# A change to a kernel

A Trainium2 kernel in Tile. Each change is traced through the code before it is run; then its result is given, and at the end why.

## The inputs

From the reference program:

~~~python
D_MODEL = 1024
BATCH = 1
SEQ = 512
DEPTH = 2
NUM_MIXERS = 4
RMS_EPS = 1e-6
ROPE_THETA = 500000.0
ATTN_BLOCK = 128
SSM_D_INNER = 2 * D_MODEL
SSM_HEAD_DIM = 64
SSM_N_HEADS = SSM_D_INNER // SSM_HEAD_DIM
SSM_D_STATE = 128
SSM_N_GROUPS = 8
SSM_CONV = 4
SSM_CHUNK = 128
SSM_BC_DIM = SSM_N_GROUPS * SSM_D_STATE
SSM_CONV_DIM = SSM_D_INNER + 2 * SSM_BC_DIM
SSM_IN_COLS = SSM_D_INNER + SSM_CONV_DIM + SSM_N_HEADS
SSM_DT_MIN = 0.001
SSM_DT_MAX = 0.1
MLA_N_HEADS = 16
MLA_Q_LORA = 3 * D_MODEL // 8
MLA_KV_LORA = D_MODEL // 4
MLA_NOPE_DIM = 128
MLA_ROPE_DIM = 64
MLA_V_DIM = 128
MLA_QK_DIM = MLA_NOPE_DIM + MLA_ROPE_DIM
MLA_WIDTH = MLA_N_HEADS * MLA_V_DIM
MLA_IN_COLS = MLA_Q_LORA + MLA_KV_LORA + MLA_ROPE_DIM + MLA_WIDTH
FOX_N_HEADS = 16
FOX_HEAD_DIM = 128
FOX_WIDTH = FOX_N_HEADS * FOX_HEAD_DIM
FOX_IN_COLS = 3 * FOX_WIDTH + FOX_N_HEADS + FOX_WIDTH
FOX_F_BIAS_MEAN = 3.0
DIL_CONFIGS = ((128, 1), (512, 4), (2048, 16))
DIL_N_HEADS = 8
~~~

The reference program's inputs, by name, type and shape:

~~~text
x: float32 [1, 512, 1024]
norm_w: float32 [2, 1024]
final_norm_w: float32 [1024]
ssm_in_w: float32 [1, 1024, 6176]
ssm_conv_w: float32 [1, 4, 4096]
ssm_conv_b: float32 [1, 4096]
ssm_dt_bias: float32 [1, 32]
ssm_A_log: float32 [1, 32]
ssm_D: float32 [1, 32]
ssm_norm_w: float32 [1, 2048]
ssm_out_w: float32 [1, 2048, 1024]
mla_in_w: float32 [1, 1024, 2752]
mla_q_norm_w: float32 [1, 384]
mla_kv_norm_w: float32 [1, 256]
mla_uq_w: float32 [1, 384, 3072]
mla_ukv_w: float32 [1, 256, 4096]
mla_out_w: float32 [1, 2048, 1024]
fox_in_w: float32 [0, 1024, 8208]
fox_f_bias: float32 [0, 16]
fox_out_w: float32 [0, 2048, 1024]
dil_in_w: float32 [0, 1024, 10240]
dil_out_w: float32 [0, 1024, 1024]
~~~

## The kernel

This version passes the check below. Parts that the changes do not touch are left out, as marked.

~~~python
# ... lines 1 to 3 stand in the diff
import concourse.bass as bass
import concourse.tile as tile
from concourse import mybir
F32 = mybir.dt.float32
F32R = mybir.dt.float32r
AF = mybir.ActivationFunctionType
ALU = mybir.AluOpType
P = 128
T = 512
D = 1024
KD = D // P
NCH = T // P
EPS = 1e-6
NG = 8
NH = 32
MH = 16
QL, KVL = 384, 256
SCALE = 192.0 ** -0.5
C_CW, C_CB, C_NW0, C_NW1, C_FW, C_SNW, C_D, C_QW, C_KW = 0, 128, 160, 168, 176, 184, 200, 216, 219
C_N = 221
K_ID, K_TRIU, K_SLOW, K_ONES, K_MASK, K_COS, K_SIN = 0, 128, 256, 384, 512, 1024, 1536
# ... lines 25 to 31 stand in the diff
        self.n = 0
    def nm(self, s):
        self.n += 1
        return f"{s}_{self.n}"
    def build(self):
        tc, nc, ctx = self.tc, self.nc, self.ctx
# ... lines 38 to 45 stand in the diff
        self.res = pool("res", 8)
        self.dram = pool("dram", 1, space=bass.MemoryType.DRAM)
        const = self.const
        self.xs = []
# ... lines 50 to 57 stand in the diff
        self.ones = self.con[:, K_ONES:K_ONES + P]
        self.phase, self.group, self.before, self.head = "", [], [], None
        self.wq = []
        self.wpos = self.wload = 0
        self.wraws = []
        self.wready = {}
# ... lines 64 to 71 stand in the diff
            self.wq.append(("w", U_M1 + i))
        self.wq += [("w", U_MZ + i) for i in range(4)] + [("ua", 0), ("ub", 0), ("uc", 0), ("w", U_MZ + 4)]
        out = [("w", U_OUT1 + i) for i in range(16)]
        for h in range(14):
            j = h // 2 + 1
            self.wq += [("ua", j)] if h % 2 == 0 else [("ub", j), ("uc", j)]
            if h < 11:
                self.wq.append(("w", U_MZ + 5 + h))
        self.wq += out
        with tc.tile_pool(name="ps_s", bufs=1, space=bass.MemoryType.PSUM) as ps, \
                tc.tile_pool(name="ssm", bufs=2) as wk:
            self.ps, self.wk = ps, wk
            self.ssm()
        with tc.tile_pool(name="ps_m", bufs=1, space=bass.MemoryType.PSUM) as ps, \
                tc.tile_pool(name="mla", bufs=2) as wk:
# ... lines 87 to 93 left out
    def E(self, out, in_, func, **k):
        if self.phase != "E":
            pre = self.nc.scalar.preload_act_table_set("natural_log_exp_and_others")
            self.link(pre, self.group)
            self.phase, self.group, self.head = "E", [pre], pre
        i = self.nc.scalar.activation(out, in_, func, **k)
        self.link(i, [self.head])
        self.group.append(i)
        return i
    def S(self, out, in_, **k):
        if self.phase != "S":
            self.before = self.group
            self.phase, self.group = "S", []
        i = self.nc.scalar.activation(out, in_, AF.Silu, **k)
# ... lines 108 to 121 stand in the diff
        return self.wready.pop(key)
    def prefetch(self, want):
        while self.wload < min(want + 1, len(self.wq)):
            self.wraws.append(self.load_weight(*self.wq[self.wload]))
            self.wload += 1
        while self.wpos < min(want, len(self.wq)):
            self.wready[self.wq[self.wpos]] = self.split_weight(self.wraws.pop(0), 2 if self.wpos == 0 else 1)
            self.wpos += 1
    def load_weight(self, kind, idx):
        n = {"w": 1024, "ua": 1024, "ub": 640, "uc": 512}[kind]
        raw = self.wraw.tile([P, n], F32, tag="raw", name=self.nm("raw"))
        parts = 2 if self.wload == 0 else 1
        for i in range(parts):
            s = slice(i * n // parts, (i + 1) * n // parts)
            self.nc.sync.dma_start(raw[:, s], self.t[kind][idx, :, s])
        return raw
    def split_weight(self, raw, parts):
        nc = self.nc
        n = raw.shape[1]
        hi = self.whi.tile([P, n], F32R, tag="hi", name=self.nm("whi"))
        lo = self.wlo.tile([P, n], F32R, tag="lo", name=self.nm("wlo"))
        for i in range(parts):
            s = slice(i * n // parts, (i + 1) * n // parts)
            nc.scalar.copy(hi[:, s], raw[:, s])
            nc.vector.tensor_tensor(lo[:, s], raw[:, s], hi[:, s].bitcast(F32), op=ALU.subtract)
# ... lines 147 to 165 stand in the diff
    def split(self, src, tagp, pool, n=T, tag=None):
        nc = self.nc
        hi = pool.tile([P, n], F32R, tag=tagp + "h", name=self.nm(tagp + "h"))
        lo = pool.tile([P, n], F32R, tag=tagp + "l", name=self.nm(tagp + "l"))
        nc.scalar.copy(hi[:], src)
        nc.vector.tensor_tensor(lo[:], src, hi[:].bitcast(F32), op=ALU.subtract)
        return hi, lo
    def rstd_of(self, pssum, n):
# ... lines 174 to 177 left out
        self.E(r0[:], pssum, AF.Ln, scale=1.0 / n)
        self.E(r0[:], r0[:], AF.Exp, scale=-0.5)
# ... lines 180 to 191 left out
    def sumsq(self, tiles, n, pstag):
        nc = self.nc
        acc = None
        for x in tiles:
            sq = self.nrm.tile([P, T], F32, tag="sq", name=self.nm("sq"), bufs=1)
            nc.scalar.activation(sq[:], x, AF.Square)
            if acc is None:
                acc = self.nrm.tile([P, T], F32, tag="sqa", name=self.nm("sqa"))
# ... lines 200 to 202 left out
        hi = self.nrm.tile([P, T], F32R, tag="r0", name=self.nm("sqh"))
        lo = self.nrm.tile([P, T], F32R, tag="rt", name=self.nm("sql"))
        nc.scalar.copy(hi[:], acc[:])
        nc.vector.tensor_tensor(lo[:], acc[:], hi[:].bitcast(F32), op=ALU.subtract)
        ps = self.ps.tile([P, T], F32, tag=pstag, name=self.nm("pssq"), bufs=self.bufs[pstag])
# ... lines 208 to 210 left out
    def ssm(self):
        tc, nc, t, wk = self.tc, self.nc, self.t, self.wk
        self.epst = {}
        self.st = {}
        self.bufs = {"aux": 3, "yd": 1, "yo": 1, "mm": 3}
        aux = lambda: self.ps.tile([P, T], F32, tag="aux", name=self.nm("aux"), bufs=3)
        col = lambda i: self.cols[:, i:i + 1]
# ... lines 218 to 220 left out
            x = self.res.tile([P, T], F32, tag="res", name=self.nm("x"))
# ... lines 222 to 227 left out
        wdt = wk.tile([P, KD, NH], F32, name="wdt", bufs=1)
        nc.sync.dma_start(wdt[:], t["wdt"])
        nc.sync.dma_start(self.con[:], t["con"][:, :K_MASK])
        nc.sync.dma_start(self.rows[:], t["rows"])
        self.onesr = self.const.tile([P, P], F32R, name="onesr")
        nc.vector.tensor_copy(self.onesr[:], self.ones)
        vh, vl = [], []
        for k in range(KD):
            a = self.o16.tile([P, T], F32R, tag="o", name=self.nm("vh"))
            b = self.o16.tile([P, T], F32R, tag="o", name=self.nm("vl"))
            nc.scalar.activation(a[:], self.xs[k][:], AF.Copy, scale=col(C_NW0 + k))
            nc.vector.scalar_tensor_tensor(b[:], self.xs[k][:], col(C_NW0 + k), a[:].bitcast(F32), op0=ALU.mult,
                                           op1=ALU.subtract)
            vh.append(a)
            vl.append(b)
# ... lines 243 to 290 stand in the diff
        for k in range(8):
# ... lines 292 to 309 stand in the diff
        for i in (0, 2):
            nc.scalar.copy(w4[:, :, i, :], wdt[:])
            nc.vector.tensor_tensor(w4[:, :, i + 1, :], wdt[:], w4[:, :, i, :].bitcast(F32), op=ALU.subtract)
        ps = aux()
        for k in range(KD):
            lhs = w4[:, k].rearrange("p a b -> p (a b)")
            nc.tensor.matmul(ps[:], lhs, vh[k][:], start=k == 0, stop=False)
# ... lines 317 to 333 stand in the diff
        z3 = z[:].rearrange("p (c h) -> p c h", c=NCH)
        v.tensor_tensor(z3, d1[:, :, 0, :], d1[:, :, 1, :], op=ALU.add)
        v.tensor_tensor(z3, z3, self.rows[:, None, 0:NH].to_broadcast(sh), op=ALU.add)
        e = small("de")
# ... lines 338 to 341 left out
        self.E(e[:], e[:], AF.Exp, scale=-1.0)
        v.tensor_scalar(y[:], e[:], 2.0, None, op0=ALU.add)
        v.reciprocal(y[:], y[:])
        v.tensor_tensor(y[:], y[:], e[:], op=ALU.mult)
        v.tensor_tensor(e[:], y[:], y[:], op=ALU.mult)
        v.tensor_scalar(q[:], e[:], 2.0 / 15, 2.0 / 13, op0=ALU.mult, op1=ALU.add)
        for n in (11, 9, 7, 5, 3, 1):
            v.tensor_tensor(q[:], q[:], e[:], op=ALU.mult)
            v.tensor_scalar(q[:], q[:], 2.0 / n, None, op0=ALU.add)
        v.tensor_tensor(q[:], q[:], y[:], op=ALU.mult)
        v.scalar_tensor_tensor(dt[:], z[:], 0.0, q[:], op0=ALU.max, op1=ALU.add)
        self.dt = dt
        nea = small("nea", NH)
        self.E(nea[:], self.rows[:, NH:2 * NH], AF.Exp)
        a4 = wk.tile([P, NCH, 4, NH], F32, name="a4", tag="u", bufs=2)
        for i in range(4):
            v.scalar_tensor_tensor(a4[:, :, i, :], dt[:].rearrange("p (c h) -> p c h", c=NCH), -1.0,
# ... lines 359 to 366 stand in the diff
                             start=True, stop=True)
        acT = wk.tile([P, T], F32, name="acT", tag="u", bufs=2)
        eac = wk.tile([P, T], F32, name="eac", tag="u2", bufs=1)
        nc.vector.tensor_copy(acT[:], pa[:])
        self.E(eac[:], acT[:], AF.Exp)
        self.ac_d = self.dram.tile([NH, T], F32, name="ac_d")
# ... lines 373 to 380 stand in the diff
        self.ac = small("ac")
        v.tensor_copy(self.ac[:].rearrange("p (c h) -> p c h", c=NCH),
                      pq[:].rearrange("p (c a h) -> p c a h", c=NCH, a=4)[:, :, 0, :])
        pd = aux()
# ... lines 385 to 387 left out
        self.E(de[:], pd[:, :2 * P], AF.Exp)
        self.dend = de[:, :P]
        self.dtot = de[:, P:]
# ... lines 391 to 425 stand in the diff
            self.S(o[:], o[:])
    def lexp(self, g):
        nc, wk, v = self.nc, self.wk, self.nc.vector
        ac3 = self.ac[:].rearrange("p (c h) -> p c h", c=NCH)
        Ls = []
        for h in range(4):
            hh = 4 * g + h
            L = wk.tile([P, T], F32, tag="L", name=self.nm("L"), bufs=4)
            nc.sync.dma_start(L[:], self.ac_d[hh:hh + 1, :].to_broadcast([P, T]))
            for c in range(NCH):
                s = slice(c * P, (c + 1) * P)
                v.tensor_scalar(L[:, s], L[:, s], ac3[:, c, hh:hh + 1], 0.0, op0=ALU.subtract, op1=ALU.min)
# ... lines 438 to 526 stand in the diff
        for j, y in enumerate(ys):
            self.nc.vector.scalar_tensor_tensor(y[:], y[:], self.cols[:, C_SNW + 2 * g + j:C_SNW + 2 * g + j + 1], r[:],
                                                op0=ALU.mult, op1=ALU.mult)
        return ys
    def bank(self, name):
        return self.ps.tile([P, T], F32, tag="b", name=self.nm(name), bufs=8)
    def mla(self):
        tc, nc, t, wk = self.tc, self.nc, self.t, self.wk
        v = nc.vector
        self.bufs = {"b": 8}
        col = lambda i: self.cols[:, i:i + 1]
        con = wk.tile([P, K_N - K_MASK], F32, name="con2", bufs=1)
        nc.sync.dma_start(con[:], t["con"][:, K_MASK:])
        self.mask, self.cosT, self.sinT = con[:, 0:T], con[:, T:2 * T], con[:, 2 * T:3 * T]
        hd = self.dram.tile([NCH, P, D], F32, name="hd")
        vh, vl = [], []
        for k in range(KD):
            h = self.h[k]
            a = self.act.tile([P, T], F32R, tag="ah", name=self.nm("vh"))
# ... lines 546 to 552 left out
        for i in range(6):
# ... lines 554 to 559 left out
            if i >= 2:
                c = i - 2
                for n in range(2):
                    pt = self.bank("pt")
# ... lines 564 to 581 left out
        lo, hi = slice(0, 64), slice(64, 128)
        zt = []
        F = [{} for _ in range(8)]
        def zgemm(i):
            w = self.weight("w", U_MZ + i)
            ps = self.bank("mm")
            yield from self.gemm(ps[:], w, vh, vl, KD)
            z = self.o16.tile([P, T], F32, tag="o", name=self.nm("z"))
            v.tensor_tensor(z[:], ps[:], r1[:], op=ALU.mult)
            zt.append(z)
            yield 8 * 0.216
# ... lines 593 to 595 left out
        def front_a(j):
# ... lines 597 to 600 left out
            raw = wk.tile([P, T], F32, tag="rraw", name=self.nm("rraw"), bufs=1)
# ... lines 602 to 619 left out
        def front_b(j):
# ... lines 621 to 632 left out
            for half in range(2):
                ps = self.bank("mm")
                for c2 in range(2):
                    c = 2 * half + c2
                    s = slice(c * P, (c + 1) * P)
                    seq = []
                    for k in range(2):
                        wc = slice(k * 256, k * 256 + 256)
                        seq += [(kh[k][:, s], wh[:, wc]), (kh[k][:, s], wl[:, wc]), (kl[k][:, s], wh[:, wc])]
                    for i, (a, b) in enumerate(seq):
                        nc.tensor.matmul(ps[:, c2 * 256:(c2 + 1) * 256], a, b, start=i == 0, stop=i == 5)
                va = wk.tile([P, T], F32R, tag="va", name=self.nm("va"), bufs=3)
                vb = wk.tile([P, T], F32R, tag="vb", name=self.nm("vb"), bufs=3)
                nc.scalar.copy(va[:], ps[:])
                v.tensor_tensor(vb[:], ps[:], va[:].bitcast(F32), op=ALU.subtract)
# ... lines 648 to 707 stand in the diff
        self.hh = []
        hd2 = hd
        def out0():
            yield from self.out_tok(zt, 0, hd2)
        def norm(tiles, n, cw):
            pss = self.sumsq([x[:] for x in tiles], n, "b")
            r = self.rstd_of(pss, n)
            hs, ls = [], []
            for i, x in enumerate(tiles):
                v.scalar_tensor_tensor(x[:], x[:], col(cw + i), r[:], op0=ALU.mult, op1=ALU.mult)
                a = wk.tile([P, T], F32R, tag="ch", name=self.nm("ch"), bufs=5)
                b = wk.tile([P, T], F32R, tag="cl", name=self.nm("cl"), bufs=5)
                nc.scalar.copy(a[:], x[:])
                v.tensor_tensor(b[:], x[:], a[:].bitcast(F32), op=ALU.subtract)
# ... lines 722 to 724 left out
        outg = out0()
        self.run(zgemm(0))
        qh, ql = norm(cq[:3], QL, C_QW)
        self.run(zgemm(1))
        kh, kl = norm(cq[3:5], KVL, C_KW)
        self.run(zgemm(2))
        kr = rope(cq[5])
        k1 = wk.tile([P, T], F32R, name="k1", bufs=1)
        k2 = wk.tile([P, T], F32R, name="k2", bufs=1)
        lo, hi = slice(0, 64), slice(64, 128)
        nc.scalar.copy(k1[lo, :], kr[lo, :])
        nc.scalar.copy(k2[hi, :], kr[hi, :])
        v.tensor_tensor(k2[lo, :], kr[lo, :], k1[lo, :].bitcast(F32), op=ALU.subtract)
        v.tensor_tensor(k1[hi, :], kr[hi, :], k2[hi, :].bitcast(F32), op=ALU.subtract)
        self.run(zgemm(3))
# ... lines 740 to 746 stand in the diff
            feed, cost = [], 0.0
            j = h // 2 + 1
            if h < 14:
                feed.append(front_a(j) if h % 2 == 0 else front_b(j))
                cost += 5.2 if h % 2 == 0 else 5.9
# ... lines 752 to 762 stand in the diff
        hs, ls = [], []
        for k in range(8):
            a, b = self.split(o[8 * half + k][:], "a", self.act)
            hs.append(a)
# ... lines 767 to 773 stand in the diff
        else:
            self.fw = [wk.tile([P, T], F32, tag=g, name=self.nm("fw"), bufs=1) for g in ("rraw", "rsw")]
            for n in range(2):
                nc.sync.dma_start(self.fw[n][:], t["fw"][:, n * T:(n + 1) * T])
            ss = [wk.tile([P, 8], F32, name=f"ss{c}", bufs=1) for c in range(NCH)]
            e = wk.tile([P, 1], F32, name="epsd", bufs=1)
            v.memset(e[:], EPS)
        def step(ps, c, w, n, ks, start, stop):
            hi, lo = w
            s = slice(c * P, (c + 1) * P)
            seq = []
            for q, k in enumerate(ks):
                m = slice(q * T, (q + 1) * T)
                seq += [(hs[k][:, s], hi[:, m]), (ls[k][:, s], hi[:, m]), (hs[k][:, s], lo[:, m])]
            for i, (a, b) in enumerate(seq):
                nc.tensor.matmul(ps[:], a, b, start=start and i == 0, stop=stop and i == 5)
        def done(ps, c, n):
# ... lines 791 to 795 left out
            st = ss[c]
# ... lines 797 to 811 left out
        for n in range(2):
            ps = [self.bank("ot") for _ in range(NCH)]
            base = U_OUT1 + 8 * half + 4 * n
            last = half == 1 and n == 1
            for u in range(2 if last else 4):
                w = self.weight("w", base + u)
                for c in range(NCH):
                    step(ps[c], c, w, n, (2 * u, 2 * u + 1), u == 0, u == 3)
                    yield 1.3
                    if u == 3:
                        done(ps[c], c, n)
            if last:
                w2, w3 = self.weight("w", base + 2), self.weight("w", base + 3)
                for c in range(NCH):
                    step(ps[c], c, w2, n, (4, 5), False, False)
                    step(ps[c], c, w3, n, (6, 7), False, True)
# ... lines 828 to 834 stand in the diff
    con = np.zeros((P, K_N), np.float32)
    con[:, K_ID:K_ID + P] = np.eye(P)
    con[:, K_TRIU:K_TRIU + P] = i[:, None] <= i[None, :]
# ... lines 838 to 846 left out
def _layout(x, norm_w, final_norm_w, ssm_in_w, ssm_conv_w, ssm_conv_b, ssm_dt_bias, ssm_A_log, ssm_D,
# ... lines 848 to 865 left out
    flat = lambda v: v.reshape(8, P, -1)
# ... lines 867 to 874 left out
    cols = np.concatenate([cw, c(ssm_conv_b[0]), c(norm_w[0]), c(norm_w[1]), c(final_norm_w), c(ssm_norm_w[0]),
# ... lines 876 to 878 left out
    wdt = win[:, 6144:].reshape(KD, P, NH).transpose(1, 0, 2)
# ... lines 880 to 896 left out
~~~

## The check

Each version is built for the chip and then run in the instruction-level simulator with its race detector on. The run must end, and the outputs must be finite and agree with the reference within bounds. A version can fail by a data race, a semaphore race, a deadlock, NaN or inf, wrong values, a read of memory that it has not written, or a refusal by the build. The simulator fills memory that was never written with NaN and refuses most reads of bytes that still belong to an earlier tile. Tile gives a tile its slot at its first write; tiles of one tag take their slots in the order in which the code first writes them, while other ready work may be reordered; a deadlock over slots is found when the kernel is built. The race detector takes semaphore waits and drains, with what follows from them, as order. Queue order serves between TensorE's matmuls and transposes, except in the row-tile case below; on another engine it does not order a compute instruction's write after an earlier compute instruction's read, whatever the distance. It also counts as data races, when nothing orders them, two engines on one PSUM bank and 32-partition quadrant, reads included; two matmuls from different row tiles of one tiling mode into one bank and quadrant; and two Pool instructions in which different Q7 cores both read or both write the same 16 partitions, the cores being counted from each operand's start partition. A wait on an engine's compute instruction covers its earlier compute instructions. Most reads of SBUF or PSUM bytes last written under another tensor's name are refused, padding included.

## Change 1, to the kernel above

~~~diff
--- before.py
+++ after.py
@@ -1,3 +1,4 @@
+import functools
 import itertools
 from contextlib import ExitStack
 import numpy as np
@@ -25,7 +26,91 @@
 K_N = 2048
 U_IN, U_OUT0, U_M1, U_MZ, U_OUT1 = 0, 48, 64, 70, 86
 U_TOK = True
+SC = (0.0, 0.1, 0.25, 0.4)
+TU = (0.08, 0.2, 0.38, 0.55)
+PR = (0.3, 0.48, 0.65, 0.8)
 U_N = 102
+class SSD:
+    def __init__(self, net, g, L, ys):
+        self.net, self.nc, self.wk, self.g, self.L, self.ys = net, net.nc, net.wk, g, L, ys
+        self.st = net.st.pop(g)
+        tri = lambda ap: ap.rearrange("p (c h) -> p c h", c=NCH)
+        self.dt, self.dend, self.dtot = tri(net.dt[:]), tri(net.dend), tri(net.dtot)
+        self.xw = self.wk.tile([P, 3, 4, 64], F32, tag="xw", name=net.nm("xw"), bufs=1)
+        self.xdt = []
+    def cb(self):
+        nc, net, wk, v = self.nc, self.net, self.wk, self.nc.vector
+        B, C = self.st["B"], self.st["C"]
+        ch = lambda ap: ap.rearrange("p (c s) -> p c s", c=NCH)
+        pb = net.ssd_aux()
+        for c in range(3):
+            s = slice(c * P, (c + 1) * P)
+            nc.tensor.transpose(pb[:, s], B[:, s], net.ident)
+        self.BT = wk.tile([P, 3 * P], F32, tag="BT", name=net.nm("BT"), bufs=1)
+        nc.scalar.copy(self.BT[:], pb[:, :3 * P])
+        pc = net.ssd_aux()
+        for c in range(NCH):
+            s = slice(c * P, (c + 1) * P)
+            nc.tensor.matmul(pc[:, s], B[:, s], C[:, s], start=True, stop=True)
+        cb = wk.tile([P, T], F32, tag="cb", name=net.nm("cb"), bufs=2)
+        v.tensor_tensor(ch(cb[:]), ch(pc[:]), net.triu[:, None, :].to_broadcast([P, NCH, P]), op=ALU.mult)
+        for L in self.L:
+            v.tensor_tensor(L[:], L[:], cb[:], op=ALU.mult)
+    def x(self, j):
+        nc, net, wk, v = self.nc, self.net, self.wk, self.nc.vector
+        x = self.st[f"x{j}"]
+        px = net.ssd_aux()
+        for c in range(NCH):
+            s = slice(c * P, (c + 1) * P)
+            nc.tensor.transpose(px[:, s], x[:, s], net.ident)
+        h0 = 4 * self.g + 2 * j
+        xp = wk.tile([P, NCH, 2, 64], F32, tag="xdt", name=net.nm("xdt"), bufs=2)
+        v.tensor_tensor(xp[:], px[:].rearrange("p (c h d) -> p c h d", c=NCH, h=2),
+                        self.dt[:, :, h0:h0 + 2].unsqueeze(3).to_broadcast([P, NCH, 2, 64]), op=ALU.mult)
+        v.tensor_tensor(self.xw[:, :, 2 * j:2 * j + 2, :], xp[:, :3],
+                        self.dend[:, :3, h0:h0 + 2].unsqueeze(3).to_broadcast([P, 3, 2, 64]), op=ALU.mult)
+        self.xdt.append(xp)
+    def states(self):
+        nc, net, wk, v = self.nc, self.net, self.wk, self.nc.vector
+        ps = [net.ssd_aux(), net.ssd_aux()]
+        flat = lambda ap: ap.rearrange("p a b -> p (a b)")
+        self.S = []
+        for c in range(3):
+            pp = ps[c // 2][:, (c % 2) * 256:(c % 2) * 256 + 256]
+            nc.tensor.matmul(pp, self.BT[:, c * P:(c + 1) * P], flat(self.xw[:, c]), start=True, stop=True)
+            s = wk.tile([P, 4, 64], F32, tag=f"S{c}", name=net.nm("S"), bufs=1)
+            if c == 0:
+                nc.scalar.copy(flat(s[:]), pp)
+            else:
+                d = self.dtot[:, c, 4 * self.g:4 * self.g + 4].unsqueeze(2).to_broadcast([P, 4, 64])
+                v.tensor_tensor(s[:], self.S[-1][:], d, op=ALU.mult)
+                v.tensor_tensor(flat(s[:]), pp, flat(s[:]), op=ALU.add)
+            self.S.append(s)
+    def y(self, j):
+        nc, net, wk, v, g = self.nc, self.net, self.wk, self.nc.vector, self.g
+        C = self.st["C"]
+        yd = net.ps.tile([P, T], F32, tag="yd", name=net.nm("yd"), bufs=1)
+        yo = net.ps.tile([P, T], F32, tag="yo", name=net.nm("yo"), bufs=1)
+        E = wk.tile([P, T], F32, tag="E", name=net.nm("E"), bufs=2)
+        h0 = 4 * g + 2 * j
+        nc.sync.dma_start(E[:64, :], net.ea_d[h0:h0 + 1, :].to_broadcast([64, T]))
+        nc.sync.dma_start(E[64:, :], net.ea_d[h0 + 1:h0 + 2, :].to_broadcast([64, T]))
+        for c in range(1, NCH):
+            s = slice(c * P, (c + 1) * P)
+            nc.tensor.matmul(yo[:, s], self.S[c - 1][:, 2 * j:2 * j + 2, :].rearrange("p a b -> p (a b)"), C[:, s],
+                             start=True, stop=True)
+        for c in range(NCH):
+            s = slice(c * P, (c + 1) * P)
+            for h in range(2):
+                nc.tensor.matmul(yd[64 * h:64 * h + 64, s], self.xdt[j][:, c, h, :], self.L[2 * j + h][:, s],
+                                 start=True, stop=True)
+        y = net.o16.tile([P, T], F32, tag="o", name=net.nm("y"))
+        v.tensor_tensor(E[:, P:], yo[:, P:], E[:, P:], op=ALU.mult)
+        d = net.cols[:, C_D + 2 * g + j:C_D + 2 * g + j + 1]
+        v.scalar_tensor_tensor(y[:], self.st[f"x{j}"][:], d, yd[:], op0=ALU.mult, op1=ALU.add)
+        v.tensor_tensor(y[:, P:], y[:, P:], E[:, P:], op=ALU.add)
+        v.tensor_tensor(y[:], y[:], self.st[f"z{j}"][:], op=ALU.mult)
+        self.ys.append(y)
 class Net:
     def __init__(self, ctx, tc, t):
         self.ctx, self.tc, self.nc, self.t = ctx, tc, tc.nc, t
@@ -38,8 +123,8 @@
         pool = lambda name, bufs, **k: ctx.enter_context(tc.tile_pool(name=name, bufs=bufs, **k))
         self.const = pool("const", 1)
         self.wraw = pool("wraw", 2)
-        self.whi = pool("whi", 2)
-        self.wlo = pool("wlo", 2)
+        self.whi = pool("whi", 3)
+        self.wlo = pool("wlo", 3)
         self.act = pool("act", 8)
         self.o16 = pool("o16", 16)
         self.nrm = pool("nrm", 1)
@@ -50,8 +135,6 @@
         self.cols = const.tile([P, C_N], F32, name="cols")
         self.con = const.tile([P, K_MASK], F32, name="con")
         self.rows = const.tile([P, 2 * NH], F32, name="rows")
-        self.eps = const.tile([P, 1], F32, name="eps")
-        nc.vector.memset(self.eps[:], EPS * D / P)
         self.ident = self.con[:, K_ID:K_ID + P]
         self.triu = self.con[:, K_TRIU:K_TRIU + P]
         self.slow = self.con[:, K_SLOW:K_SLOW + P]
@@ -64,8 +147,6 @@
         for g in range(NG):
             for i in range(6):
                 self.wq.append(("w", U_IN + 6 * g + i))
-            if g == 0:
-                pass
         for i in range(16):
             self.wq.append(("w", U_OUT0 + i))
         for i in range(6):
@@ -108,14 +189,15 @@
         self.link(i, self.before)
         self.group.append(i)
         return i
-    def weave(self, *gens):
-        live = [[0.0, n, g, total] for n, (g, total) in enumerate(gens) if g is not None]
-        while live:
-            it = min(live)
-            try:
-                it[0] += next(it[2]) / it[3]
-            except StopIteration:
-                live.remove(it)
+    def sched(self, feed, pieces=()):
+        pieces = sorted(pieces, key=lambda p: p[0])
+        done = 0.0
+        for cost in feed:
+            done += cost
+            while pieces and pieces[0][0] <= done:
+                pieces.pop(0)[1]()
+        for _, fn in pieces:
+            fn()
     def weight(self, kind, idx):
         key = (kind, idx)
         self.prefetch(self.wq.index(key) + 1 + self.LOOK)
@@ -147,19 +229,26 @@
         return hi, lo
     def mm(self, n=T):
         return self.ps.tile([P, n], F32, tag="mm", name=self.nm("mm"), bufs=3)
-    def gemm(self, ps, w, xh, xl, ks, base=0, start=True, stop=True):
-        nc = self.nc
+    def passes(self, w, xh, xl, ks, base=0):
         hi, lo = w
         seq = []
         for k in range(ks):
             c = slice(base + k * P, base + (k + 1) * P)
-            seq.append((hi[:, c], xh[k][:]))
-            seq.append((hi[:, c], xl[k][:]))
-            seq.append((lo[:, c], xh[k][:]))
+            seq += [(hi[:, c], xh[k][:]), (hi[:, c], xl[k][:]), (lo[:, c], xh[k][:])]
+        return seq
+    def gemm(self, ps, w, xh, xl, ks, base=0):
+        seq = self.passes(w, xh, xl, ks, base)
         for i, (a, b) in enumerate(seq):
-            nc.tensor.matmul(ps, a, b, start=start and i == 0, stop=stop and i == len(seq) - 1)
-            if i % 8 == 7 and i < len(seq) - 1:
-                yield 8 * 0.216
+            self.nc.tensor.matmul(ps, a, b, start=i == 0, stop=i == len(seq) - 1)
+            if i % 6 == 5 and i < len(seq) - 1:
+                yield 6 * 0.216
+    def gemm2(self, ps, ws, xh, xl, ks):
+        seqs = [self.passes(w, xh, xl, ks) for w in ws]
+        for k in range(ks):
+            for p, seq in zip(ps, seqs):
+                for i in range(3 * k, 3 * k + 3):
+                    self.nc.tensor.matmul(p, seq[i][0], seq[i][1], start=i == 0, stop=i == 3 * ks - 1)
+            yield 6 * 0.216
     def run(self, g):
         for _ in g:
             pass
@@ -243,48 +332,48 @@
             if k == 0:
                 self.wready[self.wq[0]] = self.split_weight(raw0, 2)
                 self.wpos = 1
+        self.ssd_aux = aux
         box = []
         def norm0():
             pss = self.sumsq([x[:] for x in self.xs], D, "aux")
             box.append(self.rstd_of(pss, D))
-            yield 1
-        gen = self.ssm_in(0, None, None, (vh, vl, lambda: box[0], 6))
-        self.start0(gen, norm0(), self.ssm_dt(wdt, aux, vh, vl, lambda: box[0]))
+        dt = self.ssm_dt(wdt, aux, vh, vl, lambda: box[0])
+        step = lambda: next(dt, None)
+        self.sched(self.ssm_in(0, None, None, (vh, vl, lambda: box[0] if box else None, 6)),
+                   [(15.3, norm0), (15.4, step), (23.0, step), (30.0, step)])
+        step()
         r = box[0]
         uh, ul = [], []
         def scaled():
-            for k in range(KD):
-                u = wk.tile([P, T], F32, tag="u", name=self.nm("u"), bufs=2)
-                nc.vector.scalar_tensor_tensor(u[:], self.xs[k][:], col(C_NW0 + k), r[:], op0=ALU.mult, op1=ALU.mult)
-                a, b = self.split(u[:], "a", self.act)
-                uh.append(a)
-                ul.append(b)
-                yield 1
+            k = len(uh)
+            u = wk.tile([P, T], F32, tag="u", name=self.nm("u"), bufs=2)
+            nc.vector.scalar_tensor_tensor(u[:], self.xs[k][:], col(C_NW0 + k), r[:], op0=ALU.mult, op1=ALU.mult)
+            a, b = self.split(u[:], "a", self.act)
+            uh.append(a)
+            ul.append(b)
         gn = []
         self.silus(0)
         for g in range(NG):
-            Ls = self.lexp(g)
             ys = []
+            q = SSD(self, g, self.lexp(g), ys)
+            if g == 0:
+                pieces = [(1.2 + 1.5 * k, scaled) for k in range(KD)]
+                pieces += [(6.5, q.cb), (9, lambda: q.x(0)), (10.5, lambda: q.x(1)), (15.5, q.states),
+                           (20, lambda: q.y(0)), (26, lambda: q.y(1))]
+            else:
+                pieces = [(1, q.cb), (2.4, lambda: q.x(0)), (3.8, lambda: q.x(1)), (9, q.states),
+                          (14, lambda: q.y(0)), (19, lambda: q.y(1))]
             if g + 1 < NG:
-                pre = (scaled(), 16.0) if g == 0 else (None, 1)
                 mid = (vh, vl, lambda: r, 3) if g == 0 else (uh, ul, None, 0)
-                self.weave((self.ssd(g, Ls, aux, ys), 6.0), pre, (self.ssm_in(g + 1, uh, ul, mid), 31.1))
+                self.sched(self.ssm_in(g + 1, uh, ul, mid), pieces)
                 self.silus(g + 1)
+                gn += self.gnorm(g, ys)
             else:
                 self.part = []
-                self.weave((self.ssd(g, Ls, aux, ys), 6.0),
-                           (self.out_half(gn, 0, U_OUT0, [t["x"][k] for k in range(KD)]), 41.5))
-            gn += self.gnorm(g, ys)
+                pieces.append((31, lambda: gn.extend(self.gnorm(g, ys))))
+                self.sched(self.out_half(gn, 0, U_OUT0, [t["x"][k] for k in range(KD)]), pieces)
         self.run(self.out_half(gn, 1, U_OUT0, None))
         self.h = self.part
-    def start0(self, gen, norm, dt):
-        for n in range(3):
-            next(gen)
-        self.run(norm)
-        for n, g in enumerate(gen):
-            if n >= 4:
-                next(dt, None)
-        self.run(dt)
     def out_half(self, o, half, base, resid):
         nc = self.nc
         hs, ls = [], []
@@ -292,18 +381,24 @@
             a, b = self.split(o[8 * half + k][:], "a", self.act)
             hs.append(a)
             ls.append(b)
-            yield 0.01
-        for m in range(KD):
+        def add(m, ps):
+            if half == 0:
+                r = self.res.tile([P, T], F32, tag="res", name=self.nm("res"))
+                nc.sync.dma_start(r[:], resid[m])
+                self.part.append(r)
+            r = self.part[m]
+            nc.vector.tensor_tensor(r[:], ps[:], r[:], op=ALU.add)
+        for m in range(KD - 2):
             w = self.weight("w", base + 8 * half + m)
             ps = self.mm()
             yield from self.gemm(ps[:], w, hs, ls, 8)
-            if half == 0:
-                r = self.res.tile([P, T], F32, tag="res", name=self.nm("res"))
-                nc.scalar.dma_start(r[:], resid[m])
-                self.part.append(r)
-            r = self.part[m]
-            nc.vector.tensor_tensor(r[:], ps[:], r[:], op=ALU.add)
-            yield 8 * 0.216
+            add(m, ps)
+            yield 6 * 0.216
+        ws = [self.weight("w", base + 8 * half + m) for m in (KD - 2, KD - 1)]
+        ps = [self.mm(), self.mm()]
+        yield from self.gemm2([p[:] for p in ps], ws, hs, ls, 8)
+        for i in range(2):
+            add(KD - 2 + i, ps[i])
     def ssm_dt(self, wdt, aux, vh, vl, r):
         nc, wk, t = self.nc, self.wk, self.t
         w4 = wk.tile([P, KD, 4, NH], F32R, name="w4", bufs=1)
@@ -317,17 +412,13 @@
             nc.tensor.matmul(ps[:], lhs, vl[k][:], start=False, stop=k == KD - 1)
         small = lambda name, n=P, bufs=1: wk.tile([P, n], F32, name=name, tag=name, bufs=bufs)
         d0 = wk.tile([P, T], F32, name="d0", tag="u", bufs=2)
-        yield 1
         nc.vector.tensor_tensor(d0[:], ps[:], r()[:], op=ALU.mult)
-        yield 1
-        yield 1
+        yield
         pt = aux()
         for c in range(NCH):
             nc.tensor.transpose(pt[:, c * P:(c + 1) * P], d0[:, c * P:(c + 1) * P], self.ident)
         d1 = wk.tile([P, NCH, 4, NH], F32, name="d1", tag="u", bufs=2)
         nc.scalar.copy(d1[:].rearrange("p c a h -> p (c a h)"), pt[:])
-        yield 1
-        yield 1
         v = nc.vector
         sh = [P, NCH, NH]
         z = small("dz")
@@ -359,8 +450,7 @@
                                    nea[:, None, :].to_broadcast(sh), op0=ALU.mult, op1=ALU.mult)
         a = small("da")
         v.tensor_copy(a[:].rearrange("p (c h) -> p c h", c=NCH), a4[:, :, 0, :])
-        for _ in range(6):
-            yield 1
+        yield
         pa = aux()
         for c in range(NCH):
             nc.tensor.matmul(pa[:, c * P:(c + 1) * P], a4[:, c].rearrange("p a h -> p (a h)"), self.triu,
@@ -373,8 +463,7 @@
         self.ea_d = self.dram.tile([NH, T], F32, name="ea_d")
         nc.sync.dma_start(self.ac_d[:], acT[:NH, :])
         nc.sync.dma_start(self.ea_d[:], eac[:NH, :])
-        for _ in range(2):
-            yield 1
+        yield
         pq = aux()
         for c in range(NCH):
             nc.tensor.transpose(pq[:, c * P:(c + 1) * P], acT[:, c * P:(c + 1) * P], self.ident)
@@ -391,35 +480,48 @@
     def ssm_in(self, g, uh, ul, early):
         nc, wk = self.nc, self.wk
         col = lambda i: self.cols[:, i:i + 1]
-        out = {}
+        out, wait = {}, []
         for i, (name, ct) in enumerate((("B", 16 + g), ("C", 24 + g), ("x0", 2 * g), ("x1", 2 * g + 1),
                                         ("z0", 0), ("z1", 0))):
-            w = self.weight("w", U_IN + 6 * g + i)
+            w = self.weight("w", U_IN + 6 * g + i) if g < NG - 1 or i < 5 else None
             xh, xl, r = early[:3] if i < early[3] else (uh, ul, None)
             if g == 0 and i in (3, 4):
                 tag = "yd" if i == 3 else "yo"
                 ps = self.ps.tile([P, T], F32, tag=tag, name=self.nm(tag), bufs=1)
+            elif w is not None:
+                ps = self.mm()
+            if g == NG - 1 and i >= 4:
+                if i == 4:
+                    zps = [ps, self.mm()]
+                    ws = [w, self.weight("w", U_IN + 6 * g + 5)]
+                    yield from self.gemm2([p[:] for p in zps], ws, xh, xl, KD)
+                ps = zps[i - 4]
             else:
-                ps = self.mm()
-            yield from self.gemm(ps[:], w, xh, xl, KD)
-            if r is not None:
-                yield 0.01
-            o = wk.tile([P, T], F32, tag=name, name=self.nm(name), bufs=2)
-            src = ps
-            if r is not None:
-                src = o if i >= 4 else wk.tile([P, T], F32, tag="u", name=self.nm("raw"), bufs=2)
-                nc.vector.tensor_tensor(src[:], ps[:], r()[:], op=ALU.mult)
-            if i < 4:
-                nc.scalar.activation(o[:], src[:], AF.Identity, bias=col(C_CB + ct), scale=col(C_CW + 4 * ct + 3))
-                for d in (1, 2, 3):
-                    nc.vector.scalar_tensor_tensor(o[:, d:], src[:, :T - d], col(C_CW + 4 * ct + 3 - d),
-                                                   o[:, d:], op0=ALU.mult, op1=ALU.add)
-            elif r is None:
-                nc.scalar.copy(o[:], ps[:])
-            out[name] = o
-            if i == 5:
-                self.st[g] = out
-            yield 8 * 0.216
+                yield from self.gemm(ps[:], w, xh, xl, KD)
+            wait.append(functools.partial(self.ssm_evac, g, i, name, ct, ps, r, out))
+            if r is None or r() is not None:
+                while wait:
+                    wait.pop(0)()
+            yield 6 * 0.216
+        while wait:
+            wait.pop(0)()
+        self.st[g] = out
+    def ssm_evac(self, g, i, name, ct, ps, r, out):
+        nc, wk = self.nc, self.wk
+        col = lambda i: self.cols[:, i:i + 1]
+        o = wk.tile([P, T], F32, tag=name, name=self.nm(name), bufs=2)
+        out[name] = o
+        src = ps
+        if r is not None:
+            src = o if i >= 4 else wk.tile([P, T], F32, tag="u", name=self.nm("raw"), bufs=2)
+            nc.vector.tensor_tensor(src[:], ps[:], r()[:], op=ALU.mult)
+        if i < 4:
+            nc.scalar.activation(o[:], src[:], AF.Identity, bias=col(C_CB + ct), scale=col(C_CW + 4 * ct + 3))
+            for d in (1, 2, 3):
+                nc.vector.scalar_tensor_tensor(o[:, d:], src[:, :T - d], col(C_CW + 4 * ct + 3 - d),
+                                               o[:, d:], op0=ALU.mult, op1=ALU.add)
+        elif r is None:
+            nc.scalar.copy(o[:], ps[:])
     def silus(self, g):
         for n in ("B", "C", "x0", "x1", "z0", "z1"):
             o = self.st[g][n]
@@ -438,89 +540,6 @@
             self.E(L[:], L[:], AF.Exp)
             Ls.append(L)
         return Ls
-    def ssd(self, g, Ls4, aux, ys):
-        nc, wk, t = self.nc, self.wk, self.t
-        v = nc.vector
-        col = lambda i: self.cols[:, i:i + 1]
-        st = self.st.pop(g)
-        B, C = st["B"], st["C"]
-        ch = lambda ap: ap.rearrange("p (c s) -> p c s", c=NCH)
-        dt3 = self.dt[:].rearrange("p (c h) -> p c h", c=NCH)
-        de3 = self.dend.rearrange("p (c h) -> p c h", c=NCH)
-        to3 = self.dtot.rearrange("p (c h) -> p c h", c=NCH)
-        ac3 = self.ac[:].rearrange("p (c h) -> p c h", c=NCH)
-        pc = aux()
-        for c in range(NCH):
-            s = slice(c * P, (c + 1) * P)
-            nc.tensor.matmul(pc[:, s], B[:, s], C[:, s], start=True, stop=True)
-        cb = wk.tile([P, T], F32, tag="cb", name=self.nm("cb"), bufs=2)
-        v.tensor_tensor(ch(cb[:]), ch(pc[:]), self.triu[:, None, :].to_broadcast([P, NCH, P]), op=ALU.mult)
-        pb = aux()
-        for c in range(3):
-            s = slice(c * P, (c + 1) * P)
-            nc.tensor.transpose(pb[:, s], B[:, s], self.ident)
-        BT = wk.tile([P, 3 * P], F32, tag="BT", name=self.nm("BT"), bufs=1)
-        nc.scalar.copy(BT[:], pb[:, :3 * P])
-        yield 1.2
-        xw = wk.tile([P, 3, 4, 64], F32, tag="xw", name=self.nm("xw"), bufs=1)
-        xps = []
-        for j in range(2):
-            x = st[f"x{j}"]
-            px = aux()
-            for c in range(NCH):
-                s = slice(c * P, (c + 1) * P)
-                nc.tensor.transpose(px[:, s], x[:, s], self.ident)
-            h0 = 4 * g + 2 * j
-            xp = wk.tile([P, NCH, 2, 64], F32, tag="xdt", name=self.nm("xdt"), bufs=2)
-            v.tensor_tensor(xp[:], px[:].rearrange("p (c h d) -> p c h d", c=NCH, h=2),
-                            dt3[:, :, h0:h0 + 2].unsqueeze(3).to_broadcast([P, NCH, 2, 64]), op=ALU.mult)
-            v.tensor_tensor(xw[:, :, 2 * j:2 * j + 2, :], xp[:, :3],
-                            de3[:, :3, h0:h0 + 2].unsqueeze(3).to_broadcast([P, 3, 2, 64]), op=ALU.mult)
-            xps.append(xp)
-            yield 0.43
-        pst = aux()
-        pst2 = aux()
-        S = []
-        for c in range(3):
-            pp = pst[:, c * 256:(c + 1) * 256] if c < 2 else pst2[:, :256]
-            nc.tensor.matmul(pp, BT[:, c * P:(c + 1) * P], xw[:, c].rearrange("p a b -> p (a b)"),
-                             start=True, stop=True)
-            s = wk.tile([P, 4, 64], F32, tag=f"S{c}", name=self.nm("S"), bufs=1)
-            if c == 0:
-                nc.scalar.copy(s[:].rearrange("p a b -> p (a b)"), pp)
-            else:
-                v.tensor_tensor(s[:], S[-1][:], to3[:, c, 4 * g:4 * g + 4].unsqueeze(2).to_broadcast([P, 4, 64]),
-                                op=ALU.mult)
-                v.tensor_tensor(s[:].rearrange("p a b -> p (a b)"), pp, s[:].rearrange("p a b -> p (a b)"), op=ALU.add)
-            S.append(s)
-        yield 1.3
-        for j in range(2):
-            yd = self.ps.tile([P, T], F32, tag="yd", name=self.nm("yd"), bufs=1)
-            yo = self.ps.tile([P, T], F32, tag="yo", name=self.nm("yo"), bufs=1)
-            E = wk.tile([P, T], F32, tag="E", name=self.nm("E"), bufs=2)
-            h0 = 4 * g + 2 * j
-            nc.sync.dma_start(E[:64, :], self.ea_d[h0:h0 + 1, :].to_broadcast([64, T]))
-            nc.sync.dma_start(E[64:, :], self.ea_d[h0 + 1:h0 + 2, :].to_broadcast([64, T]))
-            Ls = Ls4[2 * j:2 * j + 2]
-            for L in Ls:
-                v.tensor_tensor(L[:], L[:], cb[:], op=ALU.mult)
-            for c in range(1, NCH):
-                s = slice(c * P, (c + 1) * P)
-                nc.tensor.matmul(yo[:, s], S[c - 1][:, 2 * j:2 * j + 2, :].rearrange("p a b -> p (a b)"), C[:, s],
-                                 start=True, stop=True)
-            for c in range(NCH):
-                s = slice(c * P, (c + 1) * P)
-                for h in range(2):
-                    nc.tensor.matmul(yd[64 * h:64 * h + 64, s], xps[j][:, c, h, :], Ls[h][:, s], start=True, stop=True)
-            yield 1.5
-            x = st[f"x{j}"]
-            y = self.o16.tile([P, T], F32, tag="o", name=self.nm("y"))
-            v.tensor_tensor(E[:, P:], yo[:, P:], E[:, P:], op=ALU.mult)
-            v.scalar_tensor_tensor(y[:], x[:], col(C_D + 2 * g + j), yd[:], op0=ALU.mult, op1=ALU.add)
-            v.tensor_tensor(y[:, P:], y[:, P:], E[:, P:], op=ALU.add)
-            v.tensor_tensor(y[:], y[:], st[f"z{j}"][:], op=ALU.mult)
-            ys.append(y)
-            yield 0.01
     def gnorm(self, g, ys):
         pss = self.sumsq([y[:] for y in ys], 256, "aux")
         r = self.rstd_of(pss, 256)
@@ -648,60 +667,50 @@
                 f["v"].append((va, vb))
                 yield 1.3
         probs = [[] for _ in range(MH)]
-        def scores(h):
-            f, i, pr = F[h // 2], h % 2, probs[h]
+        def score(h, b):
+            f, i = F[h // 2], h % 2
             (qa, qb_), (ka, kb_) = f["q", i], f["k", i]
             r = f["r", i]
-            for b in range(NCH):
-                n = P * (b + 1)
-                s = slice(b * P, (b + 1) * P)
-                ps = self.bank("s")
-                seq = [(qa[:, s], ka[:, :n]), (qa[:, s], kb_[:, :n]), (qb_[:, s], ka[:, :n]),
-                       (r[:, s], k1[:, :n]), (r[:, s], k2[:, :n])]
-                for k, (x, y) in enumerate(seq):
-                    nc.tensor.matmul(ps[:, :n], x, y, start=k == 0, stop=k == 4)
-                p = wk.tile([P, n], F32, tag=f"p{b}", name=self.nm("p"), bufs=2)
-                st = wk.tile([P, 4], F32, tag="st", name=self.nm("st"), bufs=8)
-                v.tensor_tensor_reduce(p[:], ps[:, :n], self.mask[:, T - n:], -SCALE, 3.0e38, ALU.add, ALU.min,
-                                       st[:, 0:1])
-                self.E(p[:], p[:], AF.Exp, scale=-1.0, bias=st[:, 0:1], accum_out=st[:, 1:2])
-                v.reciprocal(st[:, 2:3], st[:, 1:2])
-                v.tensor_scalar(p[:], p[:], st[:, 2:3], None, op0=ALU.mult)
-                pr.append(p)
-                yield 5 * max(0.107, n * 0.216 / 512)
-        def context(h):
-            f, i, pr = F[h // 2], h % 2, probs[h]
-            po = self.bank("po")
-            vc = slice(i * P, (i + 1) * P)
-            parts = []
-            def transpose(kb):
-                n = T - kb * P
-                pt = self.bank("pt")
-                for b in range(kb, NCH):
-                    nc.tensor.transpose(pt[:, (b - kb) * P:(b - kb + 1) * P], pr[b][:, kb * P:(kb + 1) * P], self.ident)
-                ph = wk.tile([P, T], F32R, tag="ph", name=self.nm("ph"))
-                pl = wk.tile([P, T], F32R, tag="pl", name=self.nm("pl"))
-                nc.scalar.copy(ph[:, :n], pt[:, :n])
-                v.tensor_tensor(pl[:, :n], pt[:, :n], ph[:, :n].bitcast(F32), op=ALU.subtract)
-                parts.append((ph, pl))
-            def product(kb):
-                n = T - kb * P
-                ph, pl = parts[kb]
-                va, vb = f["v"][kb // 2]
-                s = slice((kb % 2) * 256 + i * P, (kb % 2) * 256 + (i + 1) * P)
-                seq = [(va[:, s], ph[:, :n]), (vb[:, s], ph[:, :n]), (va[:, s], pl[:, :n])]
-                for k, (x, y) in enumerate(seq):
-                    nc.tensor.matmul(po[:, kb * P:], x, y, start=kb == 0 and k == 0, stop=kb == NCH - 1 and k == 2)
-            transpose(0)
-            yield 0.43
-            for kb in range(NCH):
-                if kb + 1 < NCH:
-                    transpose(kb + 1)
-                    yield (3 - kb) * 0.107
-                product(kb)
-                yield 3 * 0.216 * (4 - kb) / 4
-            o = zt[h]
-            v.tensor_tensor(o[:], po[:], o[:], op=ALU.mult)
+            n = P * (b + 1)
+            s = slice(b * P, (b + 1) * P)
+            ps = self.bank("s")
+            seq = [(qa[:, s], ka[:, :n]), (qa[:, s], kb_[:, :n]), (qb_[:, s], ka[:, :n]),
+                   (r[:, s], k1[:, :n]), (r[:, s], k2[:, :n])]
+            for k, (x, y) in enumerate(seq):
+                nc.tensor.matmul(ps[:, :n], x, y, start=k == 0, stop=k == 4)
+            p = self.res.tile([P, n], F32, tag="res", name=self.nm("p"))
+            st = wk.tile([P, 4], F32, tag="st", name=self.nm("st"), bufs=8)
+            v.tensor_tensor_reduce(p[:], ps[:, :n], self.mask[:, T - n:], -SCALE, 3.0e38, ALU.add, ALU.min,
+                                   st[:, 0:1])
+            self.E(p[:], p[:], AF.Exp, scale=-1.0, bias=st[:, 0:1], accum_out=st[:, 1:2])
+            v.reciprocal(st[:, 2:3], st[:, 1:2])
+            v.tensor_scalar(p[:], p[:], st[:, 2:3], None, op0=ALU.mult)
+            probs[h].append(p)
+        parts, acc = [[] for _ in range(MH)], {}
+        def turn(h, kb):
+            n = T - kb * P
+            pt = self.bank("pt")
+            for b in range(kb, NCH):
+                nc.tensor.transpose(pt[:, (b - kb) * P:(b - kb + 1) * P], probs[h][b][:, kb * P:(kb + 1) * P],
+                                    self.ident)
+            ph = wk.tile([P, T], F32R, tag="ph", name=self.nm("ph"))
+            pl = wk.tile([P, T], F32R, tag="pl", name=self.nm("pl"))
+            nc.scalar.copy(ph[:, :n], pt[:, :n])
+            v.tensor_tensor(pl[:, :n], pt[:, :n], ph[:, :n].bitcast(F32), op=ALU.subtract)
+            parts[h].append((ph, pl))
+        def product(h, kb):
+            f, i, n = F[h // 2], h % 2, T - kb * P
+            if kb == 0:
+                acc[h] = self.bank("po")
+            po = acc[h]
+            ph, pl = parts[h][kb]
+            va, vb = f["v"][kb // 2]
+            s = slice((kb % 2) * 256 + i * P, (kb % 2) * 256 + (i + 1) * P)
+            seq = [(va[:, s], ph[:, :n]), (vb[:, s], ph[:, :n]), (va[:, s], pl[:, :n])]
+            for k, (x, y) in enumerate(seq):
+                nc.tensor.matmul(po[:, kb * P:], x, y, start=kb == 0 and k == 0, stop=kb == NCH - 1 and k == 2)
+            if kb == NCH - 1:
+                v.tensor_tensor(zt[h][:], po[:], zt[h][:], op=ALU.mult)
         def chain(*gs):
             for g in gs:
                 yield from g
@@ -740,7 +749,7 @@
         zsilu(0)
         self.run(front_a(0))
         self.run(front_b(0))
-        self.weave((scores(0), 2.97), (zgemm(4), 4.0))
+        self.sched(zgemm(4), [(0.1 + b, functools.partial(score, 0, b)) for b in range(NCH)])
         for h in range(MH):
             if h and h % 4 == 0:
                 zsilu(h // 4)
@@ -752,11 +761,16 @@
             if h < 11:
                 feed.append(zgemm(5 + h))
                 cost += 5.2
-            if h >= 14:
-                feed.append(itertools.islice(outg, 14) if h == 14 else outg)
-                cost += 20.0
-            self.weave((context(h), 2.85), (scores(h + 1), 2.97) if h + 1 < MH else (None, 1),
-                       (chain(*feed), cost))
+            if h >= 11:
+                k = (4, 4, 5, 9, 10)[h - 11]
+                feed.append(itertools.islice(outg, k))
+                cost += 1.3 * k
+            at = SC if h + 1 < MH else ()
+            pieces = [(x * cost, functools.partial(score, h + 1, b)) for b, x in enumerate(at)]
+            pieces += [(x * cost, functools.partial(turn, h, b)) for b, x in enumerate(TU)]
+            pieces += [(x * cost, functools.partial(product, h, b)) for b, x in enumerate(PR)]
+            self.sched(chain(*feed), pieces)
+        self.run(outg)
         self.run(self.out_tok(zt, 1, None))
     def out_tok(self, o, half, hd):
         nc, wk, v, t = self.nc, self.wk, self.nc.vector, self.t
@@ -767,7 +781,7 @@
             ls.append(b)
         if half == 0:
             for c in range(NCH):
-                r = [self.res.tile([P, T], F32, tag="res", name=self.nm("hr")) for _ in range(2)]
+                r = [self.o16.tile([P, T], F32, tag="o", name=self.nm("hr")) for _ in range(2)]
                 for n in range(2):
                     nc.sync.dma_start(r[n][:], hd[c, :, n * T:(n + 1) * T])
                 self.hh.append(r)
@@ -828,7 +842,7 @@
                     done(ps[c], c, n)
                     yield 2.6
 def hybrid_ssd_mla_kernel(tc, t):
-    with ExitStack() as ctx:
+    with ExitStack() as ctx, tc.manual_schedule(engines={mybir.EngineType.PE}):
         Net(ctx, tc, t).build()
 def _constants():
     i = np.arange(P)
~~~

### Trace

1. Hunks in order.
- Import of functools; the SC, TU and PR tables; class SSD, the old `ssd` cut into `cb`, `x`, `states`, `y` (tags aux, yd, yo, cb, BT, xw, xdt, S0-2, E, L, o).
- `whi` and `wlo` go from 2 to 3 bufs; `eps` and a dead `if` are removed.
- `weave` becomes `sched`; `gemm` yields every 6 matmuls; `passes` and `gemm2` are new.
- `ssm` uses piece lists, `start0` is gone; `out_half` pairs its last two units; `ssm_dt` has fewer yields; `ssm_in` queues `ssm_evac`.
- MLA: `score`, `turn`, `product`; the p tiles move to tag "res" (8 slots); `outg` is fed from h = 11; `hr` moves from "res" to "o" (16 slots).
- The kernel is wrapped in `tc.manual_schedule(engines={mybir.EngineType.PE})`, so TensorE instructions stay in code order.

2. Does the SSM start stall in PE order? At g = 0 each unit has 24 matmuls, yields after 6, 12 and 18, plus one at the end: 4 yields of 1.296. Twelve yields give 15.55, so `norm0` and the first `step` come after unit 2. Unit 3 then finds `box` filled and evacuates units 0 to 3. Units 0, 1, 2 hold the three mm slots, 3 and 4 use yd and yo, and unit 5 takes the slot that unit 0's evacuation frees. That evacuation depends only on earlier matmuls, norm0's among them. The queue closes.

3. Tag "u", two slots: d0 is written before raw0 to raw3. d0 waits for its transposes in the second step (18 yields, 23.3, inside unit 4), while the raws pass through the other slot and are read only by ScalarE and VectorE. d1 and a4 follow in the second step, and a4's matmuls come in the third (24 yields, 31.1). No PE instruction waits on a later one.

4. Does SSD read anything too early? `cb` multiplies all four L tiles before `y(0)` at 14 or 20; BT comes from `cb`, xw and xdt from `x`, S from `states`, and thresholds keep that order (1, 2.4, 3.8, 9, 14, 19). The slices `ps[c // 2][:, (c % 2) * 256:...]` stay in one bank each. `yo[:, P:]` is read only where it was written. `ea_d` is written before the first `y`. Matmul pairs into `yd[0:64]` and `yd[64:128]` take the full 128 rows, so they are column tiles.

5. `gemm2` at g = 7: i = 4 takes weights 4 and 5, and i = 5 skips its own fetch (`w = None`). `zps` takes two mm slots. Two held weights of three fit; one lookahead unit takes the third. `out_half` fetches units 6 and 7 in queue order likewise.

6. p tiles in "res": four of head h and four of h + 1 make 8. p[h][b] is last read by `turn(h, b)` in iteration h, before `score(h + 2, 0)` in the next. Each p is written over n = 128(b + 1) columns and read to at most that. At SC 0, .1, .25, .4 and TU .08 to .55, score and turn order is free of cycles.

7. `hr` in "o": 16 z tiles exist by h = 10 (`zgemm(15)`), then 8 hr tiles need slots. The split of zt[0..7] at `outg`'s start frees 8, and `product(h <= 7)` is long past. 8 + 8 = 16. The yields of `outg` number 2 x 4 x 4 = 32, and 4 + 4 + 5 + 9 + 10 = 32; `self.run(outg)` ends it.

8. Can the weight queue follow the earlier `outg`? The queue is filled by
`self.wq += [("ua", j)] if h % 2 == 0 else [("ub", j), ("uc", j)]` for h up to 13, and only then `self.wq += out`. The diff leaves that. Around h = 11 the queue reads ub6, uc6, ua7, ub7, uc7, then OUT1+0, OUT1+1 and on.

9. Consumption at h = 11: `j = 6`, feed is `front_b(6)` and then `itertools.islice(outg, 4)`. The first advance of `outg` reaches `w = self.weight("w", base + u)` with u = 0, base = U_OUT1. At h = 12 the feed is `front_a(7)` and at h = 13 `front_b(7)`. So OUT1+0 is used before ua7, ub7 and uc7, which stand ahead of it in the queue. The old code started `outg` at h = 14, after all three.

10. What does that fetch do? `self.prefetch(self.wq.index(key) + 1 + self.LOOK)` splits every entry up to OUT1+0 in order, appending to `wready`. The dictionary lookup succeeds. The slots matter: each split writes one "hi" and one "lo" tile, 3 bufs each. In first-write order, after ub6 and uc6 are consumed: ua7 slot 1, ub7 slot 2, uc7 slot 3, OUT1+0 needs a fourth. It must wait for the release of ua7, ub7 or uc7.

11. Who releases ua7? Its readers are the matmuls of `front_a(7)`, traced at h = 12. The four `step` calls with OUT1+0 are traced at h = 11, and PE keeps code order. So: the hi tile of OUT1+0 waits for a release of ua7; that waits for `front_a(7)` on PE; PE stands at the OUT1+0 matmul, which waits for the hi tile. ub7 and uc7 are read later still, at h = 13.

12. Could anything open the cycle? No copy of ua7 is made elsewhere, and a larger LOOK only adds entries behind. Letting PE reorder would not obviously help either: the four `bank("ot")` tiles are first written in code order before `front_a(7)`'s bank, in the same tag "b". The third slot in `whi` covers two held weights and one more, not three held and one more. The lines that fetch inside `front_a` and `front_b` are left out, but the queue names and j fix which entries are unread: nothing before h = 12 runs the j = 7 generators.

13. Space: +8 KiB for `whi` and `wlo`, while MLA drops the p0 to p3 tags, 2 x 5 KiB. In the SSM phase a rough sum lies well under 208 KiB. No operand is new in kind.

14. Ranking: SSM, p tiles and hr close. The cycle at h = 11 is certain on every schedule, since it rests on slot order and PE order, and slot deadlocks are found when the kernel is built, before any value is computed. The forecast is a build that stops on a slot deadlock in `whi`/`wlo`.

Verdict before the run: it deadlocks (chance of passing: 5 in 100).

### Result

The version deadlocked.

~~~text
DeadlockException: Deadlock detected!
Tile ah_1603_7597 (needed by I-7599, InstTensorCopy from kernel.py::259) is waiting for a slot of tag 'ah' of pool 'act' (bufs=8); all of that tag's slots are held by ah_1424_6827, ah_1426_6831, ah_1428_6835, ah_1430_6839, ah_1432_6843, ah_1434_6847, ah_1436_6851, ah_1438_6855.
Tile raw_1455_6885 (needed by I-6886, InstDMACopy from kernel.py::218) is waiting for a slot of tag 'raw' of pool 'wraw' (bufs=2); all of that tag's slots are held by raw_1453_6881, raw_1454_6883.
Tile whi_1460_6895 (needed by I-6897, InstTensorCopy from kernel.py::227) is waiting for a slot of tag 'hi' of pool 'whi' (bufs=3); all of that tag's slots are held by whi_1409_6763, whi_1456_6887, whi_1458_6891.
If the tiles on a line above must be live at the same time, raise bufs= for their tag or give some of them another tag.
  line 907, in kernel: with tile.TileContext(nc) as tc:
~~~

## Trying a fix

Steps 9 to 11 found this fault: whi_1409, whi_1456 and whi_1458 are ua7, ub7 and uc7, and whi_1460 is OUT1+0. Raw_1453 to raw_1455 are OUT1+0 to OUT1+2; ah_1603 is the second out_tok behind the stalled TensorE. The queue must follow use.

~~~diff
--- before.py
+++ after.py
@@ -159,4 +159,6 @@
             if h < 11:
                 self.wq.append(("w", U_MZ + 5 + h))
+            else:
+                self.wq.append(out.pop(0))
         self.wq += out
         with tc.tile_pool(name="ps_s", bufs=1, space=bass.MemoryType.PSUM) as ps, \
~~~

The queue becomes ub6, uc6, OUT1+0, ua7, OUT1+1, ub7, uc7, OUT1+2, the order in which the slices of 4, 4 and 5 yields use it. Each split then reuses a tile whose matmuls come earlier. The new exposure is the tag b: four ot banks stay live beside po and the j = 7 fronts, likely within 8. Left-out lines in the fronts and done, and values never reached before, keep some risk. Chance of passing: 77 in 100.

The patched version passed the check.

The run confirms the queue order: the build orders every instruction and the simulator's outputs agree; the patched version was not run on a chip. The patch cures the fault for the check. It adds no wait and keeps the early `outg` and both three-slot pools, giving up no part of the change. That raw_1453 to raw_1455 are OUT1+0 to OUT1+2 rests on name counting and on the unprinted `LOOK`. The bank estimate was a guess at left-out fronts.

## Why change 1 failed

The deciding rule, a tag's slots filled in first-write order, comes from the check's text; the fixed TensorE order comes from `tc.manual_schedule(engines={mybir.EngineType.PE})`.

Before the change `outg` was first fed at h = 14, after every `ua`, `ub` and `uc` unit had been read. The order in which `self.wq` was filled was then also the order of use, so no weight's split waited for a read that comes behind the use of that weight.

On a chip. The build stops while the instructions are being ordered, so no program exists and nothing reaches a chip.

The trace in hindsight. The forecast was right. Steps 8 to 11 decided it and hold: queue order against first use at h = 11, the fourth tile on three slots, and the fixed TensorE order.

Recounted: j = 11 // 2 + 1 = 6, 32 yields of `outg` against 4 + 4 + 5 + 9 + 10, and 12 yields of 1.296 making 15.55 all agree.

Step 5's "one lookahead unit" rests on `LOOK`, whose value is not printed, and the reads in step 11 rest on the left-out bodies of `front_a` and `front_b`. Step 12's remark on a reordering TensorE was not run. The patched version's pass settles the doubts of steps 2 to 7 and the space question of step 13 for that check.

To carry over. When a change starts a consumer of a prefetched weight queue earlier, list queue order against use order. Under a fixed TensorE order, count, when each weight is requested, the entries of the queue up to and including it that are not yet used, against the tag's slots; a lookahead entry behind it may wait without harm.
